# A change to a kernel

A Trainium2 kernel in Tile for eight cores. Each change is traced through the code before it is run; then its result is given, and at the end why.

## The inputs

From the reference program:

~~~python
D_MODEL = 1024
BATCH = 1
SEQ = 1024
DEPTH = 1
D_LRU = 1024
LRU_HEADS = 16
LRU_BW = D_LRU // LRU_HEADS
RG_C = 8.0
CONV_K = 4
D_SSD = 1024
SSD_HEAD_DIM = 64
SSD_HEADS = D_SSD // SSD_HEAD_DIM
SSD_GROUPS = 4
SSD_STATE = 128
SSD_CHUNK = 128
SSD_CONV_DIM = D_SSD + 2 * SSD_GROUPS * SSD_STATE
D_MIX = D_LRU + D_SSD
IN_COLS = 2 * D_LRU + D_SSD + SSD_CONV_DIM + SSD_HEADS
MOE_GROUPS = 4
EXPERTS_PER_GROUP = 8
N_EXPERTS = MOE_GROUPS * EXPERTS_PER_GROUP
TOP_K = 2
D_EXPERT = 512
MOE_BLOCK = 128
EPS = 1e-6
kernel_name = "hybrid_rglru_ssd_hmoe_trunk"
~~~

The reference program's inputs, by name, type and shape, before any split over the cores:

~~~text
x: bfloat16 [1, 1024, 1024]
norm_mix: bfloat16 [1, 1024]
w_in: bfloat16 [1, 1024, 5136]
lru_conv_w: bfloat16 [1, 4, 1024]
lru_conv_b: bfloat16 [1, 1024]
lru_wa: bfloat16 [1, 16, 64, 64]
lru_ba: bfloat16 [1, 16, 64]
lru_wx: bfloat16 [1, 16, 64, 64]
lru_bx: bfloat16 [1, 16, 64]
lru_lambda: bfloat16 [1, 1024]
lru_norm: bfloat16 [1, 1024]
ssd_conv_w: bfloat16 [1, 4, 2048]
ssd_conv_b: bfloat16 [1, 2048]
ssd_dt_bias: bfloat16 [1, 16]
ssd_a_log: bfloat16 [1, 16]
ssd_d: bfloat16 [1, 16]
ssd_norm: bfloat16 [1, 1024]
w_out: bfloat16 [1, 2048, 1024]
norm_ffn: bfloat16 [1, 1024]
w_coarse: bfloat16 [1, 1024, 4]
b_coarse: bfloat16 [1, 4]
w_fine: bfloat16 [1, 4, 1024, 8]
b_fine: bfloat16 [1, 4, 8]
w_gate: bfloat16 [1, 32, 1024, 512]
w_up: bfloat16 [1, 32, 1024, 512]
w_down: bfloat16 [1, 32, 512, 1024]
final_norm: bfloat16 [1024]
~~~

## The kernel

This version passes the check below. Parts that the changes do not touch are left out, as marked.

~~~python
from concourse import mybir
import concourse.bass as bass
import concourse.tile as tile
from concourse.libnrt import PhysicalAddress, get_dma_mask_from_physical, logical_to_physical_core_id
A = mybir.ActivationFunctionType
OP = mybir.AluOpType
AX = mybir.AxisListType
BF = mybir.dt.bfloat16
FH = mybir.dt.float16
F32 = mybir.dt.float32
FR = mybir.dt.float32r
I32 = mybir.dt.int32
U32 = mybir.dt.uint32
ET = mybir.EngineType
WS = 256.0
GROUPS = [list(range(8))]
E8 = ("core_a", "core_b", "hbm")
P = 128
T = 1024
EPS = 1e-6
BIG = 8192.0
def input_shard_spec():
# ... lines 23 to 36 left out
def kernel(tc, ins, outs, dbg=None):
    nc = tc.nc
    V, S, PE, PO, SY = nc.vector, nc.scalar, nc.tensor, nc.gpsimd, nc.sync
# ... lines 40 to 43 left out
    with pk as keep, tc.psum_pool(name="ps", bufs=1) as psp:
        turn = [0]
        def ps2(name, dt=F32, m=None):
            if m is None:
                m = turn[0] % 3
                turn[0] += 1
            n = 4096 // mybir.dt.size(dt)
            t_ = psp.tile([P, n], dt, name=name, tag=f"m{m}", bufs=1)
            return t_
        def ps1(name, dt=F32):
            n = 2048 // mybir.dt.size(dt)
            t_ = psp.tile([P, n], dt, name=name, tag="sm", bufs=2)
            return t_
        part = nc.dram_tensor("part", [T, T], BF)
        h2all = nc.dram_tensor("h2all", [T, T], BF)
        def exch(dst, src, pattern, repeat=False):
            with tc.collective(replica_groups=GROUPS, shared_outs=[dst], sems=1) as cc:
                (recv,) = cc.sems
                kw = {"repeat" if repeat else "rearrange": pattern}
                inc = cc.remote_dma_broadcast_einops(dst, src, remote_sem=recv, **kw)
                trig = cc.last_trigger
                cc.wait_inc(recv, inc, acquire=[dst])
            return trig
        def pair_swap(dst, src):
            with tc.collective(replica_groups=GROUPS, shared_outs=[dst], sems=1, alternate_barrier_sems=True) as cc:
                (recv,) = cc.sems
                for arm in tc.SwitchCoreId([ET.Pool], n=128):
# ... lines 71 to 74 left out
                    for p_ in phys:
# ... lines 76 to 78 left out
                        tot += get_dma_mask_from_physical(p_, int(arm) % 128).bit_count()
                    cc.wait_inc(recv, tot, acquire=[dst])
        def to_rank0(cc, recv, dst, src):
            for arm in tc.SwitchCoreId([ET.Pool], n=128):
                me = arm.logical % 8
                root = arm.logical - me
                phys = [logical_to_physical_core_id(root + r, arm.node_id_4, trn_type="TRN2") for r in range(8)]
                pa = PhysicalAddress.from_phys(phys[0], node_id=arm.node_id_4)
                masks = [get_dma_mask_from_physical(p_, phys[0]) for p_ in phys]
                cc.remote_dma(dst[:, me], src, remote_sem=recv, pid=pa.pnc, routing_id=pa.rid,
                              dma_engine_mask=masks[me])
                if me == 0:
                    cc.wait_inc(recv, sum(m.bit_count() for m in masks), acquire=[dst])
        def exch2(pairs, pattern):
            with tc.collective(replica_groups=GROUPS, shared_outs=[d_ for d_, _ in pairs], sems=len(pairs)) as cc:
                incs = [cc.remote_dma_broadcast_einops(d_, s_, remote_sem=cc.sems[j], rearrange=pattern)
                        for j, (d_, s_) in enumerate(pairs)]
                for j, (d_, s_) in enumerate(pairs):
                    cc.wait_inc(cc.sems[j], incs[j], acquire=[d_])
                trig = cc.last_trigger
            return trig
        def after(inst, trig):
            tc.add_manual_dep(inst.ins, trig.ins.name,
                              mybir.DependencyInfo(mybir.DependencyClass.Sync, mybir.DependencyReason.DATA))
        id32 = keep.tile([P, P], F32, name="id32")
        idb = keep.tile([P, P], BF, name="idb")
        idh = keep.tile([P, P], FH, name="idh")
        ones32 = keep.tile([P, P], F32, name="ones32")
        onesb = keep.tile([P, P], BF, name="onesb")
        iot = keep.tile([P, 8], F32, name="iot")
        iotb = keep.tile([P, 256], BF, name="iotb")
        upb = keep.tile([P, P], BF, name="upb")
        epsc = keep.tile([P, 1], F32, name="epsc")
        neg_half = keep.tile([P, 8], F32, name="neg_half")
        V.memset(neg_half[:], -0.5)
        wg = keep.tile([P, 4, 8, 512], BF, name="wg")
        wu = keep.tile([P, 4, 8, 512], BF, name="wu")
        wout = keep.tile([P, 16, T], BF, name="wout")
        info = keep.tile([P, 8, 4, 4], BF, name="info")
        rbias = keep.tile([P, 36], BF, name="rbias")
        wrb = keep.tile([P, 8, 36], BF, name="wrb")
        nf = keep.tile([P, 8], BF, name="nf")
        rcl = keep.tile([P, 8, 130], F32, name="rcl")
        rcs = keep.tile([P, 8, 130], F32, name="rcs")
        sxcm = tc.sbuf_pool(name="sx", bufs=1, side="right")
        sx = sxcm.__enter__()
        xT = sx.tile([P, 8, T], BF, name="xT")
        s1cm = tc.sbuf_pool(name="s1", bufs=1)
        s1 = s1cm.__enter__()
        def big(name, dt=F32, w=T):
            t_ = s1.tile([P, w], dt, name=name, tag=name)
            return t_
        PO.memset(idb[:], 0.0)
        PO.affine_select(out=idb[:], in_=idb[:], compare_op=OP.not_equal, fill=1.0, base=0,
                         pattern=[[-1, P]], channel_multiplier=1)
        PO.memset(id32[:], 0.0)
        PO.affine_select(out=id32[:], in_=id32[:], compare_op=OP.not_equal, fill=1.0, base=0,
                         pattern=[[-1, P]], channel_multiplier=1)
# ... lines 137 to 139 left out
        for tg in ("rr", "ii", "aa", "tt"):
            xn_ = s1.tile([P, 2, T], BF, name="xn_" + tg, tag=tg)
# ... lines 142 to 146 left out
        LX, XS, BC, GA, ZZ = range(5)
        offs = {LX: c0, GA: c0 + 1024, ZZ: c0 + 2048, XS: c0 + 3072, BC: g0 + 4096}
        wraw = {}
        for b, tg in ((LX, "w0"), (BC, "w1"), (XS, "w2"), (GA, "w3"), (ZZ, "w4")):
            wr_ = s1.tile([P, 8, P], BF, name=f"wraw{b}", tag=tg)
            wraw[b] = wr_
        wdt = s1.tile([P, 8, 2], BF, name="wdt")
        nm = s1.tile([P, 8], BF, name="nm")
        zero = s1.tile([P, T], BF, name="zero", tag="Lm")
        vec = s1.tile([32, P], BF, name="vec")
        gwb = s1.tile([P, 2, P], BF, name="gwb")
        dtb = s1.tile([P, 2], BF, name="dtb")
        alb = s1.tile([P, 2], BF, name="alb")
        wov = ins["w_out"][0].rearrange("(b p) n -> p b n", p=P)
        def load_w(b):
            SY.dma_start(out=wraw[b][:], in_=w_in[:, :, bass.ds(offs[b], P)])
        def load_wout(q):
            return SY.dma_start(out=wout[:, 4 * q:4 * q + 4, :], in_=wov[:, 4 * q:4 * q + 4, :])
        def load_e(w, nme, g):
            return SY.dma_start(out=w[:, g], in_=ins[nme][0][bass.ds(pid + 8 * g, 1)].rearrange(
                "a (p k) n -> p (a k) n", k=8))
# ... lines 168 to 216 left out
        nmf = s1.tile([P, 8], F32, name="nmf")
        V.tensor_scalar(nmf[:], nm[:], WS, None, OP.mult)
        whi, wlo, wts = {}, {}, {}
        def nm_b(n):
            return nmf[:].unsqueeze(2).broadcast_to([P, 8, n])
        wt_tag = {GA: "rr", ZZ: "ii"}
        def prep_w(b):
            wt = s1.tile([P, 8, P], F32, name="wt", tag=wt_tag.get(b, "xs"))
            wts[b] = wt
            V.tensor_tensor(wt[:], wraw[b][:], nm_b(P), OP.mult)
            wh_ = s1.tile([P, 8, P], FH, name="wh_", tag="wh", bufs=5)
            whi[b] = wh_
            S.copy(wh_[:], wt[:])
        def prep_lo(b, eng):
            wl_ = s1.tile([P, 8, P], BF, name="wl_", tag="wl", bufs=3)
            wlo[b] = wl_
            eng.tensor_tensor(wl_[:], wts[b][:], whi[b][:], OP.subtract)
        ssq = s1.tile([P, 8], F32, name="ssq")
        def xpose_in(c):
            pt = ps1("ptx", BF)
            ptv = pt[:].rearrange("p (k t) -> p k t", k=8)
            xv = xns[c // 2][:, c % 2, :].rearrange("p (d k) -> p d k", k=8)
            for k in range(8):
                PE.transpose(ptv[:, k, :], xv[:, :, k], idb[:])
            V.tensor_copy(xT[:, :, c * P:(c + 1) * P], ptv)
        def sumsq(c):
            junk = s1.tile([P, T], BF, name="junk", tag="bp")
            S.activation(junk[:], xns[c // 2][:, c % 2, :], A.Square, accum_out=ssq[:, c:c + 1])
        def proj_half(b, o, hf, mid=None):
# ... lines 246 to 257 left out
        def half_tile(name, m):
            t_ = ps2(name, m=m)
            return t_[:, 0:512]
# ... lines 261 to 273 left out
        rstd = s1.tile([P, 8], F32, name="rstd")
# ... lines 275 to 278 left out
        onesr = s1.tile([P, P], FR, name="onesr")
        V.tensor_copy(onesr[:], ones32[:])
        upf = s1.tile([P, P], F32, name="upf")
        lsr = s1.tile([P, P], FR, name="lsr")
        PO.affine_select(out=upf[:], in_=ones32[:], compare_op=OP.is_ge, fill=0.0, base=0,
                         pattern=[[1, P]], channel_multiplier=-1)
# ... lines 285 to 292 left out
        z3 = s1.tile([P, 3], F32, name="z3")
        V.memset(z3[:], 0.0)
        wbc = s1.tile([P, 8, P], FH, name="wh_", tag="wh", bufs=5)
# ... lines 296 to 301 left out
        dg = s1.tile([P, 8, P], F32, name="dg", tag="u")
        V.tensor_tensor(dg[:], id32[:].unsqueeze(1).broadcast_to([P, 8, P]),
                        rstd[:].unsqueeze(2).broadcast_to([P, 8, P]), OP.mult)
        rb = s1.tile([P, T], F32, name="rb")
# ... lines 306 to 312 left out
        wd32 = s1.tile([P, 8, 2], F32, name="wd32")
        wd = s1.tile([P, 8, 4], BF, name="wd")
# ... lines 315 to 319 left out
        vc = s1.tile([P, 32], F32, name="vc")
        V.tensor_copy(vc[:], pv[:, 0:32])
        def vcol(i):
            return vc[:, i:i + 1]
        lam = s1.tile([P, 4], F32, name="lam")
        V.scalar_tensor_tensor(lam[:, 0:1], vcol(7), -1.0, vcol(7), OP.mult, OP.min)
        hb = s1.tile([P, 2], F32, name="hb")
        V.tensor_scalar(hb[:], vc[:, 5:7], 0.5, None, OP.mult)
        Ab = s1.tile([P, 2], F32, name="Ab")
# ... lines 329 to 338 left out
        dgw = s1.tile([P, 4, P], FR, name="dgw", tag="w0")
        V.tensor_tensor(dgw[:], id32[:].unsqueeze(1).broadcast_to([P, 4, P]),
                        vc[:, 14:18].unsqueeze(2).broadcast_to([P, 4, P]), OP.mult)
        gwr = s1.tile([P, 2, P], FR, name="gwr")
        V.tensor_copy(gwr[:], gwb[:])
        pbc = ps2("pbc", m=2)
        for hf in range(2):
# ... lines 346 to 349 left out
        dtt = s1.tile([P, 8, 4], F32, name="dtt")
        dt = s1.tile([P, 8, 2], F32, name="dt")
        dt2 = s1.tile([P, 8, 2], F32, name="dt2")
# ... lines 353 to 365 left out
        dA = s1.tile([P, 8, 2], F32, name="dA")
# ... lines 367 to 372 left out
        for q, tg in enumerate(("aa", "aa", "tt", "tt")):
            if q % 2 == 0:
                Rq2 = s1.tile([P, 8, P], FR, name="Rq", tag=tg)
# ... lines 376 to 387 left out
        xh = s1.tile([P, T], FH, name="xh", tag="wh", bufs=5)
        def conv_xs(hf):
            sl_ = slice(hf * 512, (hf + 1) * 512)
            V.tensor_tensor(xsp[:, 3 + hf * 512:515 + hf * 512], pxs[hf], rb[:, sl_], OP.mult)
            V.tensor_scalar(xs[:, sl_], xsp[:, 3 + hf * 512:515 + hf * 512], vcol(13), vcol(22), OP.mult, OP.add)
            for k in (2, 1, 0):
                V.scalar_tensor_tensor(xs[:, sl_], xsp[:, k + hf * 512:k + 512 + hf * 512], vcol(10 + k), xs[:, sl_],
                                       OP.mult, OP.add)
        def silu_xs(hf):
            sl_ = slice(hf * 512, (hf + 1) * 512)
            S.activation(xs[:, sl_], xs[:, sl_], A.Silu)
        rr = big("rr")
        ii = big("ii")
        def gates(hf):
            sl_ = slice(hf * 512, (hf + 1) * 512)
            for j, dst in enumerate((rr, ii)):
                pg_ = ps1("pgate")
                PE.matmul(pg_[:, 0:512], lhsT=gwr[:, j, :], rhs=u[:, sl_], start=True, stop=True)
                S.activation(dst[:, sl_], pg_[:, 0:512], A.Tanh, bias=hb[:, j:j + 1], scale=0.5)
        Lm = s1.tile([P, 16, P], FH, name="Lm", tag="Lm")
        ea = s1.tile([P, 16, P], FH, name="ea", tag="cp")
        cd = s1.tile([P, 16], F32, name="cd")
        def seg_mm(lhs, q, m):
            pse = ps2("pse", m=m)
            for hf in range(2):
                PE.matmul(pse[:, hf * 512:(hf + 1) * 512], lhsT=lhs[:],
                          rhs=Rm[2 * q + hf].rearrange("p a l -> p (a l)"), start=True, stop=True)
            return pse
        def seg_exp(dst, q, pse):
            S.activation(dst[:].rearrange("p a l -> p (a l)")[:, q * 1024:(q + 1) * 1024], pse[:], A.Exp)
            if dst is ea:
                S.activation(cd[:, q * 8:(q + 1) * 8], pse[:].rearrange("p (a l) -> p a l", l=P)[:, :, 127], A.Exp)
        def lru_in(hf):
            sl_ = slice(hf * 512, (hf + 1) * 512)
            V.scalar_tensor_tensor(ii[:, sl_], ii[:, sl_], 1.0, u[:, sl_], OP.add, OP.mult)
        def xh_copy(hf):
            sl_ = slice(hf * 512, (hf + 1) * 512)
            V.tensor_copy(xh[:, sl_], xs[:, sl_])
        def proj_out(b, dst, hf, m):
            sl_ = slice(hf * 512, (hf + 1) * 512)
            pp = half_tile("pp", m)
            first = proj_half(b, pp, hf)
            return pp, dst[:, 3 + hf * 512:515 + hf * 512], rb[:, sl_], first
        def evac(t_):
            V.tensor_tensor(t_[1], t_[0], t_[2], OP.mult)
# ... lines 433 to 444 left out
        a2 = s1.tile([P, T], F32, name="a2", tag="xsp")
        def decays():
            for q in range(2):
                seg_exp(ea, q, seg_mm(onesr, q, 2 - q))
            gates(1)
            S.activation(aa[:], rr[:], A.Exp, bias=k4, scale=k4)
            S.activation(a2[:], aa[:], A.Square)
            S.activation(tt[:], rr[:], A.Tanh, bias=k4, scale=k4)
# ... lines 453 to 456 left out
        for hf in range(2):
# ... lines 458 to 461 left out
        bcm = s1.tile([P, T], FH, name="bcm", tag="w1")
        S.activation(bcm[:], pc[:], A.Silu, bias=vcol(23))
        BCt = s1.tile([P, 2, T], FH, name="BCt")
# ... lines 465 to 475 left out
        xdt = s1.tile([P, 8, 2, 64], FH, name="xdt", tag="w2")
        xdd = s1.tile([P, 8, 2, 64], FH, name="xdd", tag="w0")
        Lv = Lm[:].rearrange("p (c h) l -> p c h l", h=2)
        def xdt_half(hf, eng=PO):
            ptx = ps1("ptxs", FH)
            ptxv = ptx[:, 0:512].rearrange("p (c n) -> p c n", c=4)
            for c in range(4):
                PE.transpose(ptxv[:, c, :], xh[:, (4 * hf + c) * P:(4 * hf + c + 1) * P], idh[:])
            cs = slice(4 * hf, 4 * hf + 4)
            V.tensor_tensor(xdt[:, cs], ptx[:, 0:512].rearrange("p (c h q) -> p c h q", c=4, h=2),
                            dt[:, cs].unsqueeze(3).broadcast_to([P, 4, 2, 64]), OP.mult)
            eng.tensor_tensor(xdd[:, cs], xdt[:, cs], Lv[:, cs, :, 127:128].broadcast_to([P, 4, 2, 64]), OP.mult)
# ... lines 488 to 508 left out
        Bt = s1.tile([P, 8, P], FH, name="Bt", tag="wh", bufs=5)
        scm = s1.tile([P, 8, P], FH, name="scm", tag="wh", bufs=5)
# ... lines 511 to 515 left out
        Ml = s1.tile([P, 8, 2, P], FH, name="Ml", tag="lx")
        PO.tensor_tensor(Ml[:], Lv, scm[:].unsqueeze(2).broadcast_to([P, 8, 2, P]), OP.mult)
        CE = s1.tile([P, 8, 2, P], FH, name="CE", tag="u")
# ... lines 519 to 528 left out
        def payload_a(pay, ysq, y, ncol, h):
            cs = slice(h * 512, (h + 1) * 512)
            hi = pay[:, 4 * h:4 * h + 4, 0:64].bitcast(BF)
            lo = pay[:, 4 * h:4 * h + 4, 64:128].bitcast(BF)
            yv = y[:, cs].rearrange("p (s t) -> p s t", s=4)
            S.activation(hi, yv, A.Copy, scale=vcol(ncol))
            S.activation(ysq[:, cs], y[:, cs], A.Square)
            V.scalar_tensor_tensor(lo, yv, vcol(ncol), hi, OP.mult, OP.subtract)
        def payload_b(pay, ysq):
            pq = ps1("pq")
            for s_ in range(8):
                PE.matmul(pq[:, 2 * s_:2 * s_ + 1], lhsT=ysq[:, s_ * P:(s_ + 1) * P], rhs=onesb[:, 0:1],
                          start=True, stop=True)
            q2 = pay[:, :, 128:130]
            V.tensor_copy(q2[:, :, 0:1], pq[:, 0:16].rearrange("p (s o) -> p s o", o=2)[:, :, 0:1])
        payl = s1.tile([P, 8, 130], F32, name="payl", tag="bp")
        V.memset(payl[:, :, 128:130], 0.0)
        ysql = s1.tile([P, T], BF, name="ysql", tag="w1")
        Sf = s1.tile([P, 8, P], F32, name="Sf", tag="aa")
        Sh = s1.tile([P, 8, P], FH, name="Sh", tag="wh", bufs=5)
        def states(lo, hi):
            for c in range(lo, hi):
                for h in range(2):
                    V.scalar_tensor_tensor(Sf[:, c + 1, 64 * h:64 * h + 64], Sf[:, c, 64 * h:64 * h + 64],
                                           cd[:, 2 * c + h:2 * c + h + 1], pstv[:, c, 64 * h:64 * h + 64],
                                           OP.mult, OP.add)
# ... lines 555 to 572 left out
        wdn = []
        def load_down(pool, g):
            wd_ = pool.tile([P, 4, T], BF, name=f"wdn{g}")
            wdn.append(wd_)
            return SY.dma_start(out=wd_[:], in_=ins["w_down"][0][bass.ds(pid + 8 * g, 1)].rearrange(
                "a (b p) n -> p (a b) n", p=P))
        py = ps2("py", m=0)
# ... lines 580 to 587 left out
        pays = s1.tile([P, 8, 130], F32, name="pays", tag="lx")
        V.memset(pays[:, :, 128:130], 0.0)
        ysqs = s1.tile([P, T], BF, name="ysqs", tag="w3")
# ... lines 591 to 596 left out
        def wmm(pw, rc, base, hf):
            o = pw[:, hf * 512:(hf + 1) * 512]
            for r in range(8):
                wv = wout[:, base + r, hf * 512:(hf + 1) * 512]
                PE.matmul(o, lhsT=rc[:, r, 0:64].bitcast(BF), rhs=wv, start=(r == 0), stop=False)
                PE.matmul(o, lhsT=rc[:, r, 64:128].bitcast(BF), rhs=wv, start=False, stop=(r == 7))
# ... lines 603 to 609 left out
        s3 = s3cm.__enter__()
        xo = s3.tile([P, T], BF, name="xo")
        nfb = s3.tile([P, T], BF, name="nfb")
        fnb = s3.tile([P, T], BF, name="fnb")
        after(SY.dma_start(out=xo[:], in_=x2d[bass.ds(c0, P), :]), trig_s)
        after(SY.dma_start(out=nfb[:], in_=ins["norm_ffn"].broadcast_to([P, T])), trig_s)
        after(SY.dma_start(out=fnb[:], in_=ins["final_norm"].unsqueeze(0).broadcast_to([P, T])), trig_s)
# ... lines 617 to 620 left out
        for j in range(2):
            sgu = s3.tile([P, 2, 4, 256], F32, name="sgu", tag=f"sgsu{j}")
            PO.memset(sgu[:], 0.0)
            sgs.append(sgu[:, 0])
            sus.append(sgu[:, 1])
        pws = ps2("pws", m=2)
        wmm(pws, rcs, 8, 0)
        wmm(pws, rcs, 8, 1)
        msch.__exit__(None, None, None)
        rs = s3.tile([P, 4], F32, name="rs")
        def mean_sq(j, rc):
            V.tensor_reduce(rs[:, j:j + 1], rc[:, :, 128:130].rearrange("p r f -> p f r"), axis=AX.XY, op=OP.add)
            V.tensor_scalar(rs[:, j:j + 1], rs[:, j:j + 1], 1.0 / T, EPS, OP.mult, OP.add)
            PO.tensor_tensor(rs[:, j:j + 1], rs[:, j:j + 1], neg_half[:, 0:1], OP.pow)
        msch = tc.manual_schedule(engines={ET.PE, ET.DVE, ET.Activation})
        msch.__enter__()
        wr = s3.tile([P, 8, 36], F32, name="wr")
        V.tensor_tensor(wr[:], wrb[:], nf[:].unsqueeze(2).broadcast_to([P, 8, 36]), OP.mult)
        mean_sq(0, rcl)
        x2 = s3.tile([P, T], F32, name="x2")
        V.scalar_tensor_tensor(x2[:], pwl[:], rs[:, 0:1], xo[:], OP.mult, OP.add)
        mean_sq(1, rcs)
        h2 = s3.tile([P, T], BF, name="h2")
        rs2 = s3.tile([P, 4], F32, name="rs2")
        jk = s3.tile([P, T], BF, name="jk", tag="hid0")
        for h in range(2):
            cs = slice(h * 512, (h + 1) * 512)
            V.scalar_tensor_tensor(x2[:, cs], pws[:, cs], rs[:, 1:2], x2[:, cs], OP.mult, OP.add)
            S.activation(jk[:, cs], x2[:, cs], A.Square, scale=1.0 / 32, accum_out=rs2[:, 2 + h:3 + h])
        def rsq_of(src2, dst, rows=slice(0, P)):
            V.tensor_scalar(dst, src2[:, 0:1], src2[:, 1:2], EPS, OP.add, OP.add)
            PO.tensor_tensor(dst, dst, neg_half[rows, 0:1], OP.pow)
        x2n = s3.tile([P, 512], F32, name="x2n", tag="XT", bufs=2)
        V.tensor_tensor(x2n[:], x2[:, 0:512], nfb[:, 0:512], OP.mult)
        rsq_of(rs2[:, 2:4], rs2[:, 0:1])
        x2T = s3.tile([P, 8, P], F32, name="x2T", tag="XT", bufs=2)
        x2v = x2[:].rearrange("p (d k) -> p d k", k=8)
        for q in range(2):
# ... lines 659 to 661 left out
            (V.tensor_copy if q else S.copy)(x2T[:, 4 * q:4 * q + 4, :], pt[:].rearrange("p (k t) -> p k t", k=4))
        S.activation(h2[:, 0:512], x2n[:], A.Copy, scale=rs2[:, 0:1])
        V.scalar_tensor_tensor(h2[:, 512:], x2[:, 512:], rs2[:, 0:1], nfb[:, 512:], OP.mult, OP.mult)
        msch.__exit__(None, None, None)
        trig_h = exch(h2all[:], h2[:], "R P F -> S (R P) F", True)
        plg = ps1("plg")
        for k in range(8):
            PE.matmul(plg[:, 0:36], lhsT=x2T[:, k, :], rhs=wr[:, k, :], start=(k == 0), stop=(k == 7))
        lg = s3.tile([P, 36], F32, name="lg")
        V.scalar_tensor_tensor(lg[:], plg[:, 0:36], rs2[:, 0:1], rbias[:], OP.mult, OP.add)
        c8 = s3.tile([P, 8], F32, name="c8")
        V.memset(c8[:], -3.0e38)
        V.tensor_copy(c8[:, 0:4], lg[:, 0:4])
        cm = s3.tile([P, 8], F32, name="cm")
        ci = s3.tile([P, 8], U32, name="ci")
        fm = s3.tile([P, 8], F32, name="fm")
        fi = s3.tile([P, 8], U32, name="fi")
        V.max(cm[:], c8[:])
        V.max_index(ci[:], cm[:], c8[:])
        cif = s3.tile([P, 1], F32, name="cif")
        V.tensor_copy(cif[:], ci[:, 0:1])
        oh = s3.tile([P, 4], F32, name="oh")
        V.tensor_scalar(oh[:], iot[:, 0:4], cif[:, 0:1], None, OP.is_equal)
        gs = s3.tile([P, 4], F32, name="gs")
        ce = s3.tile([P, 4], F32, name="ce")
        V.tensor_scalar(gs[:, 1:2], cm[:, 0:1], -1.0, None, OP.mult)
        S.activation(ce[:], lg[:, 0:4], A.Exp, bias=gs[:, 1:2], accum_out=gs[:, 0:1])
        sel4 = s3.tile([P, 8, 4], F32, name="sel4")
        V.tensor_tensor(sel4[:], lg[:, 4:36].rearrange("p (g e) -> p e g", g=4),
                        oh[:].unsqueeze(1).broadcast_to([P, 8, 4]), OP.mult)
        sel = s3.tile([P, 8], F32, name="sel")
# ... lines 693 to 695 left out
        fif = s3.tile([P, 2], F32, name="fif")
        V.tensor_copy(fif[:], fi[:, 0:2])
        ww = s3.tile([P, 4], F32, name="ww")
        V.tensor_sub(ww[:, 0:1], fm[:, 1:2], fm[:, 0:1])
        S.activation(ww[:, 1:2], ww[:, 0:1], A.Exp)
        warm = s3.tile([P, 1], F32, name="warm")
# ... lines 702 to 705 left out
        o1 = s3.tile([P, 8], F32, name="o1")
        o2 = s3.tile([P, 8], F32, name="o2")
# ... lines 708 to 711 left out
        G = s3.tile([P, 8, 4], F32, name="G")
        V.tensor_tensor(G[:, :, 0:4], o1[:].unsqueeze(2).broadcast_to([P, 8, 4]),
                        oh[:].unsqueeze(1).broadcast_to([P, 8, 4]), OP.mult)
        Wt = s3.tile([P, 8, 4], F32, name="Wt")
        trig_g = exch(Wt[:], G[:], "R P S F -> S P R F")
        after(load_down(sd, 1), trig_g)
        ALL = mybir.ALL_ENGINES
        why = "counts of routed tokens"
        sl, regs, hids = {}, [], []
        def x_in(g, b):
            return wout[:, 8 + 2 * g + b, :]
        def x_t(g):
            return wout[:, 2 * g:2 * g + 2, :].rearrange("p a (k t) -> p (a k) t", k=4)
        msch = tc.manual_schedule(engines={ET.PE, ET.DVE, ET.Activation, ET.Pool})
        msch.__enter__()
        Mk = s3.tile([P, 8, 4], BF, name="Mk")
        V.tensor_scalar(Mk[:], Wt[:, :, 0:4], 0.0, None, OP.is_gt)
        pm = s3.tile([P, 8, 4], F32, name="pm")
# ... lines 730 to 734 left out
        PE.matmul(pposv, lhsT=upb[:], rhs=Mk[:], start=True, stop=False)
# ... lines 736 to 739 left out
        ptot = ps1("ptot")
# ... lines 741 to 743 left out
        nx = s3.tile([P, 4, 8], F32, name="nx")
        nxs = s3.tile([P, 16], F32, name="nxs")
        PO.memset(nxs[:], 0.0)
        nxi = s3.tile([P, 16], I32, name="nxi")
        def counts():
            V.tensor_scalar(nxs[:, 0:4], ptot[:, 0:4], 1.0, 256.0, OP.max, OP.min)
            V.tensor_copy(nxs[:, 4:8], ptot[:, 0:4])
            V.tensor_tensor(nx[:], ptot[:, 0:4].unsqueeze(2).broadcast_to([P, 4, 8]),
                            th[:].unsqueeze(1).broadcast_to([P, 4, 8]), OP.is_gt)
            V.tensor_reduce(nxs[:, 8:9], nx[:, :, 0], axis=AX.X, op=OP.add)
            V.tensor_reduce(nxs[:, 9:10], nx[:, :, 1:8], axis=AX.XY, op=OP.add)
            V.tensor_reduce(nxs[:, 10:14], nx[:, :, 1:8], axis=AX.X, op=OP.add)
            V.tensor_copy(nxi[:], nxs[:])
        ohs = {}
        def onehot(g, nb=2):
            oh_ = s3.tile([P, 8, 256], BF, name="oh_", tag="ohs", bufs=2)
            ohs[g] = oh_
            for r in range(8):
                V.tensor_scalar(oh_[:, r, 0:nb * P], iotb[:, 0:nb * P], pm[:, r, g:g + 1], None, OP.is_equal)
        def pick(g, nb=2):
            pin = ps2("pin")
            pinv = pin[:, 0:4 * nb].rearrange("p (b f) -> p b f", f=4)
            for b in range(nb):
                for r in range(8):
                    PE.matmul(pinv[:, b, :], lhsT=ohs[g][:, r, b * P:(b + 1) * P], rhs=info[:, r, g, :],
                              start=(r == 0), stop=(r == 7))
            return pinv
        def place(g, pinv, nb=2, sfx=None):
            sfx = sfx or str(g)
            pl = s3.tile([P, 2, 4], F32, name="pl", tag="pl" + sfx)
            V.tensor_copy(pl[:, 0:nb], pinv)
            ix = s3.tile([P, 2], I32, name="ix", tag="ix" + sfx)
            V.scalar_tensor_tensor(ix[:, 0:nb], pl[:, 0:nb, 0], BIG, pl[:, 0:nb, 1], OP.add, OP.add)
            tk = s3.tile([P, 2], F32, name="tk", tag="tk" + sfx)
            for b in range(nb):
                last = PO.indirect_dma_start(out=x_in(g, b), out_offset=None, in_=h2all[:],
                                             in_offset=bass.IndirectOffsetOnAxis(ap=ix[:, b:b + 1], axis=0),
                                             bounds_check=T - 1, oob_is_err=False)
            PO.tensor_add(tk[:, 0:nb], pl[:, 0:nb, 2], pl[:, 0:nb, 3])
            return (ix, tk), last
        def xpose(g, b, eng=None):
            Xv = x_in(g, b).rearrange("p (d k) -> p d k", k=8)
            pt = ps1("ptX", BF)
            ptv = pt[:].rearrange("p (k t) -> p k t", k=8)
            for k in range(8):
                PE.transpose(ptv[:, k, :], Xv[:, :, k], idb[:])
            (eng or (S.copy if b else V.tensor_copy))(x_t(g)[:, :, b * P:(b + 1) * P], ptv)
        def half_gu(g, w, ncol, rg):
            XT = x_t(0 if rg is None else g)
            pg = ps2("pg")
            pgv = pg[:].rearrange("p (b t) -> p b t", b=4)
            for b in range(4):
                for k in range(8):
                    o = pgv[:, b, 0:ncol]
                    x_ = XT[:, k, 0:ncol]
                    if rg is not None:
                        o = o.shape_from_register(rg[0])
                        x_ = x_.shape_from_register(rg[0])
                    PE.matmul(o, lhsT=w[:, g, k, b * P:(b + 1) * P], rhs=x_, start=(k == 0), stop=(k == 7))
            gate = w is wg
            dst = (sgs if gate else sus)[g % 2][:, :, 0:ncol]
            o, i = (dst, pgv[:, :, 0:ncol])
            if rg is not None:
                o, i = o.shape_from_register(rg[1]), i.shape_from_register(rg[1])
            S.activation(o, i, A.Silu if gate else A.Copy)
        def glu(g, ncol, hid):
            V.tensor_tensor(hid[:, :, 0:ncol], sgs[g % 2][:, :, 0:ncol], sus[g % 2][:, :, 0:ncol], OP.mult)
        scats = []
        def down(g, b, slot=None, hid=None):
            ix, tk = slot or sl[g]
            hid = hid or hids[g]
            pd = ps2("pd")
            for hf in range(2):
                for q in range(4):
                    PE.matmul(pd[:, hf * 512:(hf + 1) * 512], lhsT=hid[:, q, b * P:(b + 1) * P],
                              rhs=wdn[g][:, q, hf * 512:(hf + 1) * 512], start=(q == 0), stop=(q == 3))
            yo = s3.tile([P, T], BF, name="yo", tag="yo", bufs=4)
            S.activation(yo[:, 0:512], pd[:, 0:512], A.Copy, scale=tk[:, b:b + 1])
            V.tensor_scalar(yo[:, 512:], pd[:, 512:], tk[:, b:b + 1], None, OP.mult)
            sc = PO.indirect_dma_start(out=part[:], out_offset=bass.IndirectOffsetOnAxis(ap=ix[:, b:b + 1], axis=0),
                                       in_=yo[:], in_offset=None, bounds_check=T - 1, oob_is_err=False)
            if len(scats) < 12:
                for o_ in scats:
                    tc.declare_no_dep(sc.ins, o_.ins, reason="disjoint rows")
                scats.append(sc)
            return sc
        for g in range(4):
            hid = s3.tile([P, 4, 256], BF, name="hid", tag=f"hid{g}")
# ... lines 832 to 835 left out
        _, ns = nc.values_load_multi_w_load_instructions(
            nxi[0:1, 0:4], engines=[ET.PE, ET.Activation], min_val=1, max_val=256, skip_runtime_bounds_check_because=why)
# ... lines 838 to 844 left out
        sl[0], _ = place(0, pin)
        onehot(1)
        sl[1], _ = place(1, pick(1))
        onehot(2)
        xpose(0, 0, S.copy)
        sl[2], _ = place(2, pick(2))
        xpose(0, 1, V.tensor_copy)
        onehot(3)
        half_gu(0, wg, 256, regs[0])
        _, nt = nc.values_load_multi_w_load_instructions(
            nxi[0:1, 4:10], engines=ALL, min_val=0, max_val=T, skip_runtime_bounds_check_because=why)
        ntok, nsec, nany = nt[0:4], nt[4], nt[5]
        xpose(1, 0, S.copy)
        sl[3], g3 = place(3, pick(3))
        for g in range(2, 4):
            after(load_down(s3, g), g3)
        xpose(1, 1, V.tensor_copy)
        for g in range(4):
# ... lines 863 to 867 left out
            half_gu(g, wu, 256, regs[g])
            glu(g, 256, hids[g])
            if g > 0:
                down(g - 1, 0)
        msch.__exit__(None, None, None)
        with tc.If(nsec > 0):
            for g in range(4):
                with tc.If(ntok[g] > 128):
                    down(g, 1)
            with tc.If(nany > 0):
                V.tensor_scalar(pm[:], pm[:], -128.0, None, OP.add)
                for g in range(4):
                    n = nc.values_load(nxi[0:1, 10 + g:11 + g], min_val=0, max_val=7,
                                       skip_runtime_bounds_check_because=why)
                    with tc.For_i(0, n):
                        V.tensor_scalar(pm[:, :, g], pm[:, :, g], -128.0, None, OP.add)
                        onehot(g, 1)
                        slot, _ = place(g, pick(g, 1), 1, "x")
                        Xv = x_in(g, 0).rearrange("p (d k) -> p d k", k=8)
                        pt = ps1("ptX", BF)
                        ptv = pt[:].rearrange("p (k t) -> p k t", k=8)
                        for k in range(8):
                            PE.transpose(ptv[:, k, :], Xv[:, :, k], idb[:])
                        V.tensor_copy(x_t(0)[:, :, 0:P], ptv)
                        half_gu(g, wg, P, None)
                        half_gu(g, wu, P, None)
                        glu(g, P, hids[0])
                        down(g, 0, slot, hids[0])
        down(3, 0)
        sel = s3.tile([P, 112], BF, name="sel16")
        V.memset(sel[:], 0.0)
        with nc.allow_low_precision("zeros and ones"):
            V.tensor_reduce(sel[:, 48:64], idb[:].rearrange("p (g j) -> p j g", g=8), axis=AX.X, op=OP.add)
        pfs = [[ps1("pf"), ps2("pf")], [ps1("pf"), ps2("pf")]]
        of = s3.tile([P, T], BF, name="of", tag="h2")
        jk = s3.tile([P, T], BF, name="jk2", tag="hid0")
        partv = part[:].rearrange("(s c p) f -> s c p f", c=8, p=16)
        exch2([(wout[:, 8 + 4 * h:12 + 4 * h, :], partv[:, 4 * h:4 * h + 4]) for h in range(2)],
              "R S c p F -> S (R p) c F")
        oall = wout[:, 0:8, :]
        rank = SY.partition_id()
        outv = out[0].rearrange("(r p) f -> p r f", p=P)
        xfs = []
        for h in range(2):
            xf = s3.tile([P, T], F32, name="xf", tag="XT", bufs=2)
            xfs.append(xf)
        def half_rows(h):
            return slice(64 * h, 64 * h + 64)
        def sq_of(h, j):
            rows, cs = half_rows(h), slice(j * 512, (j + 1) * 512)
            S.activation(jk[rows, cs], x2[rows, cs], A.Square, scale=1.0 / 32, accum_out=rs2[rows, 2 + j:3 + j])
        def add_up(h, j, sq=True):
            rows, cs = half_rows(h), slice(j * 512, (j + 1) * 512)
            for c in range(4):
                PE.matmul(pfs[h][j][rows, 0:512], lhsT=sel[:, 48 - 16 * c:112 - 16 * c], rhs=wout[:, 8 + 4 * h + c, cs],
                          start=(c == 0), stop=(c == 3))
            V.tensor_tensor(x2[rows, cs], x2[rows, cs], pfs[h][j][rows, 0:512], OP.add)
            if sq:
                sq_of(h, j)
        def norm_of(h):
            rows = half_rows(h)
            V.tensor_tensor(xfs[h][rows], x2[rows], fnb[rows], OP.mult)
            rsq_of(rs2[rows, 2:4], rs2[rows, 1:2], rows)
        def scale_of(h):
            rows = half_rows(h)
            S.activation(of[rows, 0:512], xfs[h][rows, 0:512], A.Copy, scale=rs2[rows, 1:2])
            V.tensor_scalar(of[rows, 512:], xfs[h][rows, 512:], rs2[rows, 1:2], None, OP.mult)
        def send_of(h):
            rows = half_rows(h)
            to_rank0(fin, fin.sems[h], oall[rows], of[rows])
            with tc.If(rank == 0):
                SY.dma_start(out=outv[rows], in_=oall[rows])
        with tc.collective(replica_groups=GROUPS, shared_outs=[oall], sems=2) as fin:
            with tc.manual_schedule(engines={ET.PE, ET.DVE, ET.Activation}):
                add_up(0, 0)
                add_up(0, 1)
                norm_of(0)
                add_up(1, 0, False)
                scale_of(0)
                sq_of(1, 0)
                add_up(1, 1)
            send_of(0)
            with tc.manual_schedule(engines={ET.PE, ET.DVE, ET.Activation}):
                norm_of(1)
                scale_of(1)
            send_of(1)
        s3cm.__exit__(None, None, None)
        sdcm.__exit__(None, None, None)
def thr_tile(nc, pool, iot):
    th = pool.tile([P, 8], F32, name="th")
    nc.vector.tensor_scalar(th[:], iot[:, 0:8], 128.0, 128.0, OP.mult, OP.add)
    return th
~~~

## The check

Each version is built for the chip and then run in the instruction-level simulator with its race detector on. The run must end, and the outputs must be finite and agree with the reference within bounds. A version can fail by a data race, a semaphore race, a deadlock, NaN or inf, wrong values, a read of memory that it has not written, or a refusal by the build. The simulator fills memory that was never written with NaN and refuses most reads of bytes that still belong to an earlier tile. Tile gives a tile its slot at its first write; tiles of one tag take their slots in the order in which the code first writes them, while other ready work may be reordered; a deadlock over slots is found when the kernel is built.

## Change 1, to the kernel above

~~~diff
--- before.py
+++ after.py
@@ -89,14 +89,6 @@
                               dma_engine_mask=masks[me])
                 if me == 0:
                     cc.wait_inc(recv, sum(m.bit_count() for m in masks), acquire=[dst])
-        def exch2(pairs, pattern):
-            with tc.collective(replica_groups=GROUPS, shared_outs=[d_ for d_, _ in pairs], sems=len(pairs)) as cc:
-                incs = [cc.remote_dma_broadcast_einops(d_, s_, remote_sem=cc.sems[j], rearrange=pattern)
-                        for j, (d_, s_) in enumerate(pairs)]
-                for j, (d_, s_) in enumerate(pairs):
-                    cc.wait_inc(cc.sems[j], incs[j], acquire=[d_])
-                trig = cc.last_trigger
-            return trig
         def after(inst, trig):
             tc.add_manual_dep(inst.ins, trig.ins.name,
                               mybir.DependencyInfo(mybir.DependencyClass.Sync, mybir.DependencyReason.DATA))
@@ -623,6 +615,11 @@
             PO.memset(sgu[:], 0.0)
             sgs.append(sgu[:, 0])
             sus.append(sgu[:, 1])
+        yo2 = []
+        for j in range(2):
+            yo = s3.tile([P, T], BF, name="yo2", tag=f"yo2{j}")
+            PO.memset(yo[:], 0.0)
+            yo2.append(yo)
         pws = ps2("pws", m=2)
         wmm(pws, rcs, 8, 0)
         wmm(pws, rcs, 8, 1)
@@ -663,7 +660,10 @@
         S.activation(h2[:, 0:512], x2n[:], A.Copy, scale=rs2[:, 0:1])
         V.scalar_tensor_tensor(h2[:, 512:], x2[:, 512:], rs2[:, 0:1], nfb[:, 512:], OP.mult, OP.mult)
         msch.__exit__(None, None, None)
-        trig_h = exch(h2all[:], h2[:], "R P F -> S (R P) F", True)
+        Wt = s3.tile([P, 8, 4], F32, name="Wt")
+        hgcm = tc.collective(replica_groups=GROUPS, shared_outs=[h2all[:], Wt[:]], sems=2)
+        hg = hgcm.__enter__()
+        inc_h = hg.remote_dma_broadcast_einops(h2all[:], h2[:], remote_sem=hg.sems[0], repeat="R P F -> S (R P) F")
         plg = ps1("plg")
         for k in range(8):
             PE.matmul(plg[:, 0:36], lhsT=x2T[:, k, :], rhs=wr[:, k, :], start=(k == 0), stop=(k == 7))
@@ -712,12 +712,15 @@
         G = s3.tile([P, 8, 4], F32, name="G")
         V.tensor_tensor(G[:, :, 0:4], o1[:].unsqueeze(2).broadcast_to([P, 8, 4]),
                         oh[:].unsqueeze(1).broadcast_to([P, 8, 4]), OP.mult)
-        Wt = s3.tile([P, 8, 4], F32, name="Wt")
-        trig_g = exch(Wt[:], G[:], "R P S F -> S P R F")
+        inc_g = hg.remote_dma_broadcast_einops(Wt[:], G[:], remote_sem=hg.sems[1], rearrange="R P S F -> S P R F")
+        trig_g = hg.last_trigger
+        hg.wait_inc(hg.sems[1], inc_g, acquire=[Wt[:]])
+        hg.wait_inc(hg.sems[0], inc_h, acquire=[h2all[:]])
+        hgcm.__exit__(None, None, None)
         after(load_down(sd, 1), trig_g)
         ALL = mybir.ALL_ENGINES
         why = "counts of routed tokens"
-        sl, regs, hids = {}, [], []
+        sl, regs, regs2, hids = {}, [], [], []
         def x_in(g, b):
             return wout[:, 8 + 2 * g + b, :]
         def x_t(g):
@@ -747,10 +750,9 @@
         nxi = s3.tile([P, 16], I32, name="nxi")
         def counts():
             V.tensor_scalar(nxs[:, 0:4], ptot[:, 0:4], 1.0, 256.0, OP.max, OP.min)
-            V.tensor_copy(nxs[:, 4:8], ptot[:, 0:4])
             V.tensor_tensor(nx[:], ptot[:, 0:4].unsqueeze(2).broadcast_to([P, 4, 8]),
                             th[:].unsqueeze(1).broadcast_to([P, 4, 8]), OP.is_gt)
-            V.tensor_reduce(nxs[:, 8:9], nx[:, :, 0], axis=AX.X, op=OP.add)
+            V.tensor_scalar(nxs[:, 4:8], nx[:, :, 0], 511.0, 1.0, OP.mult, OP.add)
             V.tensor_reduce(nxs[:, 9:10], nx[:, :, 1:8], axis=AX.XY, op=OP.add)
             V.tensor_reduce(nxs[:, 10:14], nx[:, :, 1:8], axis=AX.X, op=OP.add)
             V.tensor_copy(nxi[:], nxs[:])
@@ -768,7 +770,7 @@
                     PE.matmul(pinv[:, b, :], lhsT=ohs[g][:, r, b * P:(b + 1) * P], rhs=info[:, r, g, :],
                               start=(r == 0), stop=(r == 7))
             return pinv
-        def place(g, pinv, nb=2, sfx=None):
+        def place(g, pinv, nb=2, sfx=None, dst=None):
             sfx = sfx or str(g)
             pl = s3.tile([P, 2, 4], F32, name="pl", tag="pl" + sfx)
             V.tensor_copy(pl[:, 0:nb], pinv)
@@ -776,7 +778,7 @@
             V.scalar_tensor_tensor(ix[:, 0:nb], pl[:, 0:nb, 0], BIG, pl[:, 0:nb, 1], OP.add, OP.add)
             tk = s3.tile([P, 2], F32, name="tk", tag="tk" + sfx)
             for b in range(nb):
-                last = PO.indirect_dma_start(out=x_in(g, b), out_offset=None, in_=h2all[:],
+                last = PO.indirect_dma_start(out=dst if nb == 1 else x_in(g, b), out_offset=None, in_=h2all[:],
                                              in_offset=bass.IndirectOffsetOnAxis(ap=ix[:, b:b + 1], axis=0),
                                              bounds_check=T - 1, oob_is_err=False)
             PO.tensor_add(tk[:, 0:nb], pl[:, 0:nb, 2], pl[:, 0:nb, 3])
@@ -812,14 +814,27 @@
         def down(g, b, slot=None, hid=None):
             ix, tk = slot or sl[g]
             hid = hid or hids[g]
-            pd = ps2("pd")
+            if b:
+                pd = ps2("pd")
+                pds = [pd[:, 0:512], pd[:, 512:]]
+            else:
+                pda, pdb = ps1("pda"), ps1("pdb")
+                pds = [pda[:], pdb[:]]
             for hf in range(2):
                 for q in range(4):
-                    PE.matmul(pd[:, hf * 512:(hf + 1) * 512], lhsT=hid[:, q, b * P:(b + 1) * P],
-                              rhs=wdn[g][:, q, hf * 512:(hf + 1) * 512], start=(q == 0), stop=(q == 3))
-            yo = s3.tile([P, T], BF, name="yo", tag="yo", bufs=4)
-            S.activation(yo[:, 0:512], pd[:, 0:512], A.Copy, scale=tk[:, b:b + 1])
-            V.tensor_scalar(yo[:, 512:], pd[:, 512:], tk[:, b:b + 1], None, OP.mult)
+                    o, w = pds[hf], wdn[g][:, q, hf * 512:(hf + 1) * 512]
+                    if b:
+                        o, w = o.shape_from_register(regs2[g][0]), w.shape_from_register(regs2[g][0])
+                    PE.matmul(o, lhsT=hid[:, q, b * P:(b + 1) * P], rhs=w, start=(q == 0), stop=(q == 3))
+            if b:
+                yo = yo2[g % 2]
+                S.activation(yo[:].rearrange("p (h n) -> p h n", h=2).shape_from_register(regs2[g][1]),
+                             pd[:].rearrange("p (h n) -> p h n", h=2).shape_from_register(regs2[g][1]),
+                             A.Copy, scale=tk[:, b:b + 1])
+            else:
+                yo = s3.tile([P, T], BF, name="yo", tag="yo", bufs=3)
+                S.activation(yo[:, 0:512], pds[0], A.Copy, scale=tk[:, b:b + 1])
+                V.tensor_scalar(yo[:, 512:], pds[1], tk[:, b:b + 1], None, OP.mult)
             sc = PO.indirect_dma_start(out=part[:], out_offset=bass.IndirectOffsetOnAxis(ap=ix[:, b:b + 1], axis=0),
                                        in_=yo[:], in_offset=None, bounds_check=T - 1, oob_is_err=False)
             if len(scats) < 12:
@@ -851,9 +866,15 @@
         xpose(0, 1, V.tensor_copy)
         onehot(3)
         half_gu(0, wg, 256, regs[0])
-        _, nt = nc.values_load_multi_w_load_instructions(
-            nxi[0:1, 4:10], engines=ALL, min_val=0, max_val=T, skip_runtime_bounds_check_because=why)
-        ntok, nsec, nany = nt[0:4], nt[4], nt[5]
+        _, n2 = nc.values_load_multi_w_load_instructions(
+            nxi[0:1, 4:8], engines=[ET.PE, ET.Activation], min_val=1, max_val=512, skip_runtime_bounds_check_because=why)
+        for g in range(4):
+            rg = []
+            for eng in (PE, S):
+                reg = eng.shape_register(4 + g)
+                eng.move_shape([reg], [[(1, n2[g])] if eng is PE else [(1, n2[g]), (512, 2)]])
+                rg.append(reg)
+            regs2.append(rg)
         xpose(1, 0, S.copy)
         sl[3], g3 = place(3, pick(3))
         for g in range(2, 4):
@@ -865,35 +886,38 @@
                 if g < 3:
                     xpose(g + 1, 0)
                     xpose(g + 1, 1)
+            if g == 3:
+                recm = tc.collective(replica_groups=GROUPS, shared_outs=[wout[:, 8 + 4 * h:12 + 4 * h, :] for h in range(2)],
+                                     sems=2)
+                rec = recm.__enter__()
             half_gu(g, wu, 256, regs[g])
             glu(g, 256, hids[g])
             if g > 0:
                 down(g - 1, 0)
+                down(g - 1, 1)
+        down(3, 1)
+        down(3, 0)
         msch.__exit__(None, None, None)
-        with tc.If(nsec > 0):
+        nany = nc.values_load(nxi[0:1, 9:10], engines=ALL, min_val=0, max_val=28, skip_runtime_bounds_check_because=why)
+        with tc.If(nany > 0):
+            V.tensor_scalar(pm[:], pm[:], -128.0, None, OP.add)
             for g in range(4):
-                with tc.If(ntok[g] > 128):
-                    down(g, 1)
-            with tc.If(nany > 0):
-                V.tensor_scalar(pm[:], pm[:], -128.0, None, OP.add)
-                for g in range(4):
-                    n = nc.values_load(nxi[0:1, 10 + g:11 + g], min_val=0, max_val=7,
-                                       skip_runtime_bounds_check_because=why)
-                    with tc.For_i(0, n):
-                        V.tensor_scalar(pm[:, :, g], pm[:, :, g], -128.0, None, OP.add)
-                        onehot(g, 1)
-                        slot, _ = place(g, pick(g, 1), 1, "x")
-                        Xv = x_in(g, 0).rearrange("p (d k) -> p d k", k=8)
-                        pt = ps1("ptX", BF)
-                        ptv = pt[:].rearrange("p (k t) -> p k t", k=8)
-                        for k in range(8):
-                            PE.transpose(ptv[:, k, :], Xv[:, :, k], idb[:])
-                        V.tensor_copy(x_t(0)[:, :, 0:P], ptv)
-                        half_gu(g, wg, P, None)
-                        half_gu(g, wu, P, None)
-                        glu(g, P, hids[0])
-                        down(g, 0, slot, hids[0])
-        down(3, 0)
+                n = nc.values_load(nxi[0:1, 10 + g:11 + g], min_val=0, max_val=7,
+                                   skip_runtime_bounds_check_because=why)
+                with tc.For_i(0, n):
+                    V.tensor_scalar(pm[:, :, g], pm[:, :, g], -128.0, None, OP.add)
+                    onehot(g, 1)
+                    slot, _ = place(g, pick(g, 1), 1, "x", wout[:, 2, :])
+                    Xv = wout[:, 2, :].rearrange("p (d k) -> p d k", k=8)
+                    pt = ps1("ptX", BF)
+                    ptv = pt[:].rearrange("p (k t) -> p k t", k=8)
+                    for k in range(8):
+                        PE.transpose(ptv[:, k, :], Xv[:, :, k], idb[:])
+                    V.tensor_copy(x_t(0)[:, :, 0:P], ptv)
+                    half_gu(g, wg, P, None)
+                    half_gu(g, wu, P, None)
+                    glu(g, P, hids[0])
+                    down(g, 0, slot, hids[0])
         sel = s3.tile([P, 112], BF, name="sel16")
         V.memset(sel[:], 0.0)
         with nc.allow_low_precision("zeros and ones"):
@@ -902,36 +926,43 @@
         of = s3.tile([P, T], BF, name="of", tag="h2")
         jk = s3.tile([P, T], BF, name="jk2", tag="hid0")
         partv = part[:].rearrange("(s c p) f -> s c p f", c=8, p=16)
-        exch2([(wout[:, 8 + 4 * h:12 + 4 * h, :], partv[:, 4 * h:4 * h + 4]) for h in range(2)],
-              "R S c p F -> S (R p) c F")
+        incs = [rec.remote_dma_broadcast_einops(wout[:, 8 + 4 * h:12 + 4 * h, :], partv[:, 4 * h:4 * h + 4],
+                                                remote_sem=rec.sems[h], rearrange="R S c p F -> S (R p) c F")
+                for h in range(2)]
+        trig_r = rec.last_trigger
+        for h in range(2):
+            rec.wait_inc(rec.sems[h], incs[h], acquire=[wout[:, 8 + 4 * h:12 + 4 * h, :]])
+        recm.__exit__(None, None, None)
         oall = wout[:, 0:8, :]
         rank = SY.partition_id()
         outv = out[0].rearrange("(r p) f -> p r f", p=P)
         xfs = []
         for h in range(2):
-            xf = s3.tile([P, T], F32, name="xf", tag="XT", bufs=2)
+            xf = s3.tile([P, 512], F32, name="xf", tag="XT", bufs=2)
             xfs.append(xf)
         def half_rows(h):
             return slice(64 * h, 64 * h + 64)
         def sq_of(h, j):
             rows, cs = half_rows(h), slice(j * 512, (j + 1) * 512)
             S.activation(jk[rows, cs], x2[rows, cs], A.Square, scale=1.0 / 32, accum_out=rs2[rows, 2 + j:3 + j])
-        def add_up(h, j, sq=True):
+        def mm_of(h, j):
             rows, cs = half_rows(h), slice(j * 512, (j + 1) * 512)
             for c in range(4):
                 PE.matmul(pfs[h][j][rows, 0:512], lhsT=sel[:, 48 - 16 * c:112 - 16 * c], rhs=wout[:, 8 + 4 * h + c, cs],
                           start=(c == 0), stop=(c == 3))
+        def add_up(h, j):
+            rows, cs = half_rows(h), slice(j * 512, (j + 1) * 512)
             V.tensor_tensor(x2[rows, cs], x2[rows, cs], pfs[h][j][rows, 0:512], OP.add)
-            if sq:
-                sq_of(h, j)
         def norm_of(h):
             rows = half_rows(h)
-            V.tensor_tensor(xfs[h][rows], x2[rows], fnb[rows], OP.mult)
+            V.tensor_tensor(xfs[h][rows], x2[rows, 0:512], fnb[rows, 0:512], OP.mult)
             rsq_of(rs2[rows, 2:4], rs2[rows, 1:2], rows)
-        def scale_of(h):
+        def scale_a(h):
             rows = half_rows(h)
-            S.activation(of[rows, 0:512], xfs[h][rows, 0:512], A.Copy, scale=rs2[rows, 1:2])
-            V.tensor_scalar(of[rows, 512:], xfs[h][rows, 512:], rs2[rows, 1:2], None, OP.mult)
+            S.activation(of[rows, 0:512], xfs[h][rows], A.Copy, scale=rs2[rows, 1:2])
+        def scale_b(h):
+            rows = half_rows(h)
+            V.scalar_tensor_tensor(of[rows, 512:], x2[rows, 512:], rs2[rows, 1:2], fnb[rows, 512:], OP.mult, OP.mult)
         def send_of(h):
             rows = half_rows(h)
             to_rank0(fin, fin.sems[h], oall[rows], of[rows])
@@ -939,17 +970,30 @@
                 SY.dma_start(out=outv[rows], in_=oall[rows])
         with tc.collective(replica_groups=GROUPS, shared_outs=[oall], sems=2) as fin:
             with tc.manual_schedule(engines={ET.PE, ET.DVE, ET.Activation}):
-                add_up(0, 0)
-                add_up(0, 1)
+                pwarm = ps2("pwarm")
+                for k in range(8):
+                    m_ = PE.matmul(pwarm[:, 0:512], lhsT=onesb[:], rhs=wdn[3][:, k // 2, 0:512], start=(k == 0),
+                                   stop=(k == 7))
+                    if k == 0:
+                        after(m_, trig_r)
+                for h in range(2):
+                    for j in range(2):
+                        mm_of(h, j)
+                for j in range(2):
+                    add_up(0, j)
+                    sq_of(0, j)
                 norm_of(0)
-                add_up(1, 0, False)
-                scale_of(0)
+                scale_a(0)
+                add_up(1, 0)
+                scale_b(0)
                 sq_of(1, 0)
                 add_up(1, 1)
+                sq_of(1, 1)
             send_of(0)
             with tc.manual_schedule(engines={ET.PE, ET.DVE, ET.Activation}):
                 norm_of(1)
-                scale_of(1)
+                scale_a(1)
+                scale_b(1)
             send_of(1)
         s3cm.__exit__(None, None, None)
         sdcm.__exit__(None, None, None)
~~~

### Trace

1. Hunks in order.
   - `exch2` is deleted.
   - Two zeroed tiles `yo2` (tags `yo20`, `yo21`) join pool `s3`.
   - `exch(h2all…)` and `exch(Wt…)` merge into one collective `hg` with two semaphores; `Wt` is created earlier.
   - `counts` fills `nxs[:, 4:8]` with `511*nx+1` and no longer writes column 8.
   - `place` gains `dst`.
   - `down` puts b=0 in two "sm" banks and b=1 in an "m" tile with register shapes; `yo` goes from 4 slots to 3.
   - Shape registers 4 to 7 are set on PE and S.
   - Collective `rec` is entered at g=3 and exited after the overflow block.
   - Second blocks run unconditionally; `down(3, 0)` moves up; only `nany` guards a branch; overflow gathers into `wout[:, 2, :]`.
   - The tail gets `mm_of`, `scale_a`, `scale_b`, a half-size `xf` and `pwarm`.

2. Merged `hg`. Does anything read `h2all` or `Wt` early? `Wt` is first read by `V.tensor_scalar(Mk[:], Wt[:, :, 0:4]…)`, and `h2all` by the gathers in `place`. Both follow `hg.wait_inc(hg.sems[1], inc_g, acquire=[Wt[:]])` and `hg.wait_inc(hg.sems[0], inc_h, acquire=[h2all[:]])`. Each transfer has its own semaphore, so increments of one cannot fill the other. `G` is written before its send in the text. `trig_h` is gone; no printed line reads it, and the left-out lines cannot be judged here.

3. `counts`. With threshold `th[:,0]=128`, a count of 100 gives nx=0 and n2=1; a count of 200 gives n2=512. Both lie in `min_val=1, max_val=512`. Column 8 of `nxs` keeps the zero of `PO.memset(nxs[:], 0.0)`, so the copy to `nxi` reads written bytes. `nany` is column 9, at most 4*7=28, matching `max_val=28`. The old `ntok`, `nsec` and `nt` have no printed reader left.

4. `down(g, 1)`, count 200. PE writes 512 columns in each of two banks; S reads `[(1, 512), (512, 2)]`, all 1024, and fills `yo`. One column group per matmul is one bank, as the Trainium skill's PSUM page demands. Count 100: PE writes columns 0 and 512; S reads exactly columns 0 and 512. Do the other columns of `yo2` hold unwritten bytes for the scatter? `PO.memset(yo[:], 0.0)` filled all 1024, so no.

5. What does that scatter write when block 1 is empty? The one-hot matches nothing for slots 128 to 255, so `pl` is 0 and `ix = 0 + BIG + 0 = 8192`, beyond `bounds_check=T - 1` with `oob_is_err=False`; nothing lands. `tk` is 0 there, written by `PO.tensor_add`. `hid[:, q, 128:256]` is written by `glu(g, 256, …)` over `sgs`/`sus`, zeroed at creation. Operands are finite.

6. Reuse of `yo2[g % 2]`: g=0 and g=2 share slot 0. S at g=2 overwrites what the scatter of g=0 reads; they are the same tile, so the ordinary dependency orders them. The `declare_no_dep` lines cover only scatter pairs. Count of `scats`: 8 in the straight code plus 4 traced in the loops is 12, the same limit as before (3+4+4+1). Are rows disjoint? `G` multiplies by the single-group one-hot `oh`, and the two choices are different experts, so a token reaches a core in at most one g. Within one g, slots are distinct positions. The reason holds for the new order too.

7. PSUM in `down(g, 0)`: `pda`, `pdb` take both "sm" slots. For the first trip (g=1, `down(0,0)`) PE writes pda then pdb; S evacuates pda, V evacuates pdb; the next "sm" users are later transposes or another `down`. Each slot has a reader that depends on its matmuls, on `tk` and on a `yo` slot, so likely no cycle arises. In the overflow loop `ptX` is copied out before `half_gu`, leaving slots for pda and pdb. S and V now read separate banks. `yo` with 3 slots: the fourth first write waits for the first scatter, which is earlier in Pool order.

8. Early `rec`. It lets peers write `wout[:, 8:16]`. Who still touches those blocks after entry at g=3? Gathers via `x_in` end with `place(3, …)`; reads end with `xpose(g + 1, …)` under `if g < 3`, whose last trip is g=2. (Lines 863-867 are left out, but the printed context shows that guard.) `half_gu(3, wu, …)` reads `x_t(3)=wout[:, 6:8]`, outside. Overflow was the danger: it used `x_in(g, 0)` in 8..15. It now passes `wout[:, 2, :]`, and reads that same block back. That block is the first half of `x_t(1)`, dead after `half_gu(1, wu…)`; the result goes to `x_t(0)`, blocks 0 and 1. No overlap remains.

9. Could a quick core's `rec` entry mix with `hg` on a slow peer? The quick core has passed `hg.wait_inc` on both semaphores, so every peer has already sent, hence passed its own start in `hg`. Likewise `fin` follows `rec.wait_inc`. Pool order at g=3: the entry depends on transposes of group 3, whose PSUM copies are on S and V ahead of any later scatter, so no ring is visible.

10. `part` is read by `rec.remote_dma_broadcast_einops(… partv …)` after all twelve scatters in the text. Each is an ordinary write of `part` ahead of that read, so it waits for them. `acquire` per half precedes `mm_of`.

11. Tail PSUM: `pfs` takes two consecutive m indices, `pwarm` the third, so all three m tiles coexist; two "sm" slots hold `pfs[h][0]`. `pwarm` reads `onesb` and `wdn[3]`, both written; nobody reads it. `after(m_, trig_r)` points backward to a trigger already in the program.

12. Tail values. `add_up(0,0)`, `sq_of(0,0)`, `add_up(0,1)`, `sq_of(0,1)` precede `norm_of(0)`, so `rs2[0:64, 2:4]` is complete. For h=1, `sq_of(1, 0)` and `sq_of(1, 1)` precede `norm_of(1)`. `xf` is 512 wide and `scale_a` reads 512; `scale_b` computes x2*rs*fnb for the other half. Same product. Operands start on matching partitions 0 or 64.

13. Space: the growth is 2*2048 less one `yo` of 2048, net 2048 bytes. Printed sums: keep about 110172; two down tiles in `sd`, assumed, 16384; in `s3` the large ones are 6144+16384+4096+2048+8192+8192+8192+6144+4096+16384+1152 = 81024, plus roughly 2400 of small ones. That is near 209980 against about 208 KiB. About 3 KB remain, but left-out tiles keep this from being exact.

14. Shape registers: `shape_register(4 + g)` reaches 7. The setup of `regs` is left out and the Trainium skill does not say how many exist; the dimension order `[(1, n), (512, 2)]` matches the innermost-first reading that step 4 used. No fault follows from printed lines.

15. Weighing: no fault was found. The riskiest new access is a peer's write into `wout[:, 8:16]` while the overflow loop still runs; it is closed by `place(g, pick(g, 1), 1, "x", wout[:, 2, :])`. Residual risk lies in space and in left-out register setup. The forecast is that the version should pass.

Verdict before the run: it passes the check (chance of passing: 77 in 100).

### Result

The version passed the check.

## Why change 1 passed

A near version read memory that it had not written, or went out of bounds:

~~~text
concourse.bass_interp.WorkerFailure: Worker process crashed during simulation: 1 (exit code 1), 2 (exit code 1), 3 (exit code 1), 4 (exit code 1), 5 (exit code 1), 6 (exit code 1), 7 (exit code 1), 8 (exit code 1)
Worker 1 raised RuntimeError: Attempt to read data for psum tensor pd_1947 (id: 59) accessed memory that's potentially conflicting with
- py_1218 (line 51, id: 35)
- pg_1700 (line 51, id: 49)
- pg_1843 (line 51, 
~~~

From that version to this one (the hunks that bear on the fault; 11 others are left out):

~~~diff
--- before.py
+++ after.py
@@ -624,4 +616,9 @@
             sgs.append(sgu[:, 0])
             sus.append(sgu[:, 1])
+        yo2 = []
+        for j in range(2):
+            yo = s3.tile([P, T], BF, name="yo2", tag=f"yo2{j}")
+            PO.memset(yo[:], 0.0)
+            yo2.append(yo)
         pws = ps2("pws", m=2)
         wmm(pws, rcs, 8, 0)
@@ -812,14 +815,25 @@
             ix, tk = slot or sl[g]
             hid = hid or hids[g]
-            pd = ps2("pd")
+            if b:
+                pd = ps2("pd")
+                pds = [pd[:, 0:512], pd[:, 512:]]
+            else:
+                pda, pdb = ps1("pda"), ps1("pdb")
+                pds = [pda[:], pdb[:]]
             for hf in range(2):
                 for q in range(4):
-                    o, w = pd[:, hf * 512:(hf + 1) * 512], wdn[g][:, q, hf * 512:(hf + 1) * 512]
+                    o, w = pds[hf], wdn[g][:, q, hf * 512:(hf + 1) * 512]
                     if b:
-                        o, w = o.shape_from_register(regs2[g]), w.shape_from_register(regs2[g])
+                        o, w = o.shape_from_register(regs2[g][0]), w.shape_from_register(regs2[g][0])
                     PE.matmul(o, lhsT=hid[:, q, b * P:(b + 1) * P], rhs=w, start=(q == 0), stop=(q == 3))
-            yo = s3.tile([P, T], BF, name="yo", tag="yo", bufs=4)
-            S.activation(yo[:, 0:512], pd[:, 0:512], A.Copy, scale=tk[:, b:b + 1])
-            V.tensor_scalar(yo[:, 512:], pd[:, 512:], tk[:, b:b + 1], None, OP.mult)
+            if b:
+                yo = yo2[g % 2]
+                S.activation(yo[:].rearrange("p (h n) -> p h n", h=2).shape_from_register(regs2[g][1]),
+                             pd[:].rearrange("p (h n) -> p h n", h=2).shape_from_register(regs2[g][1]),
+                             A.Copy, scale=tk[:, b:b + 1])
+            else:
+                yo = s3.tile([P, T], BF, name="yo", tag="yo", bufs=3)
+                S.activation(yo[:, 0:512], pds[0], A.Copy, scale=tk[:, b:b + 1])
+                V.tensor_scalar(yo[:, 512:], pds[1], tk[:, b:b + 1], None, OP.mult)
             sc = PO.indirect_dma_start(out=part[:], out_offset=bass.IndirectOffsetOnAxis(ap=ix[:, b:b + 1], axis=0),
                                        in_=yo[:], in_offset=None, bounds_check=T - 1, oob_is_err=False)
@@ -854,9 +868,12 @@
         half_gu(0, wg, 256, regs[0])
         _, n2 = nc.values_load_multi_w_load_instructions(
-            nxi[0:1, 4:8], engines=[ET.PE], min_val=1, max_val=512, skip_runtime_bounds_check_because=why)
+            nxi[0:1, 4:8], engines=[ET.PE, ET.Activation], min_val=1, max_val=512, skip_runtime_bounds_check_because=why)
         for g in range(4):
-            reg = PE.shape_register(4 + g)
-            PE.move_shape([reg], [[(1, n2[g])]])
-            regs2.append(reg)
+            rg = []
+            for eng in (PE, S):
+                reg = eng.shape_register(4 + g)
+                eng.move_shape([reg], [[(1, n2[g])] if eng is PE else [(1, n2[g]), (512, 2)]])
+                rg.append(reg)
+            regs2.append(rg)
         xpose(1, 0, S.copy)
         sl[3], g3 = place(3, pick(3))
~~~

The easiest place to break was the second-block `down(g, 1)`. With few tokens, PE writes only `n2[g]` columns of each bank, because `o.shape_from_register(regs2[g][0])` carries the count: at `n2[g]` = 1 that is column 0 of each half of `pd`.

The near version shortened the matmul in the same way, yet evacuated in full: `S.activation(yo[:, 0:512], pd[:, 0:512], …)` and `V.tensor_scalar(yo[:, 512:], pd[:, 512:], …)`. The columns that PE had skipped still belonged to earlier tiles of that slot. Its message says so: reading `pd_1947` touched memory "potentially conflicting with" `py_1218`, `pg_1700` and `pg_1843`. The rule, no read of bytes still held by an earlier tile, comes from the check and the message.

Here the evacuation reads `pd[:].rearrange("p (h n) -> p h n", h=2).shape_from_register(regs2[g][1])`, with the shape `[(1, n2[g]), (512, 2)]`: the same columns that were written. The scatter still sends all 1024 columns of `yo`, so the destination has to be a tile written in full beforehand; `PO.memset(yo[:], 0.0)` on the two `yo2` tiles does that.

The early `rec` is the other risk. Peers may write `wout[:, 8:16]` after entry, and overflow now gathers into `wout[:, 2, :]`, outside it.

On a chip. No chip run of this version is shown, and a pass in the simulator leaves that open.

The trace in hindsight. The forecast was right. Step 4 decided it: it matched the written columns with the read ones and found the memset behind the scatter.

Step 9 is false in "every peer has already sent, hence passed its own start in `hg`" as following from "has passed `hg.wait_inc`": that call only declares a count and holds no engine; this core's later reads and writes of `Wt` and `h2all` wait for it. Its "Likewise `fin` follows `rec.wait_inc`" rests on the same mistake: `rec.wait_inc` itself holds no engine; later accesses of `wout[:, 8:16]`, such as the matmuls of `mm_of`, wait for the counts of `rec`.

Step 11's "two consecutive m indices, `pwarm` the third" holds: three successive `ps2` turns modulo 3.

Step 13 assumed the tiles of `sd` (its keep total is the sum of the printed `keep` tiles), and step 14 guessed at the register limit and dimension order; the pass settles that both build and run in the simulator. Step 8 leaned on partly omitted lines.

To carry over. When a register shortens a matmul's output, check that the evacuation reads exactly the written columns, and that any tile later sent in full was filled beforehand.
